# A change to a kernel

A Trainium2 kernel in Tile. Each change is traced through the code before it is run; then its result is given, and at the end why.

## The inputs

From the reference program:

~~~python
D_MODEL = 1024
BATCH = 1
SEQ = 512
DEPTH = 2
CHUNK = 64
N_META = 16
N_HEADS_A = 8
HEAD_DIM = 64
D_A = N_HEADS_A * HEAD_DIM
N_IDX_HEADS = 8
IDX_DIM = HEAD_DIM
TOPK_MAX = 256
POOL_WINDOWS = (2, 4, 8, 16)
N_POOL_GROUPS = len(POOL_WINDOWS)
D_B = D_MODEL // 2
POOL_GROUP_DIM = D_B // N_POOL_GROUPS
Q_BLOCK = 128
ROPE_THETA = 10000.0
EPS = 1e-6
NEG_INF = -1e30
IN_WIDTHS = (D_A, HEAD_DIM, HEAD_DIM, D_A, D_B, D_B, N_IDX_HEADS * IDX_DIM, IDX_DIM, N_IDX_HEADS, 2 * D_MODEL)
D_IN = sum(IN_WIDTHS)
kernel_name = 'hybrid_dsa_pool_gated_block'
_drawn_inputs = setup_inputs
def setup_inputs(seed: int = 0) -> dict:
    key = jax.random.key(seed)
    ks = jax.random.split(key, 12)
    def nrm(k, shape, scale):
        return scale * jax.random.normal(k, shape, jnp.float32)
    return {
        'x': nrm(ks[0], (BATCH, SEQ, D_MODEL), 1.0),
        'meta_tokens': nrm(ks[1], (N_META, D_MODEL), 1.0),
        'norm_gain': 1.0 + nrm(ks[2], (DEPTH, D_MODEL), 0.05),
        'w_in': nrm(ks[3], (DEPTH, D_MODEL, D_IN), D_MODEL ** -0.5),
        'q_norm_gain': 1.0 + nrm(ks[4], (DEPTH, HEAD_DIM), 0.05),
        'k_norm_gain': 1.0 + nrm(ks[5], (DEPTH, HEAD_DIM), 0.05),
        'pool_w': nrm(ks[6], (DEPTH, N_POOL_GROUPS, POOL_GROUP_DIM, POOL_GROUP_DIM), POOL_GROUP_DIM ** -0.5),
        'pool_b': nrm(ks[7], (DEPTH, D_B), 0.02),
        'pool_scale': 1.0 + nrm(ks[8], (DEPTH, D_B), 0.1),
        'w_branch_a': nrm(ks[9], (DEPTH, D_A, D_MODEL), D_A ** -0.5),
        'w_branch_b': nrm(ks[10], (DEPTH, D_B, D_MODEL), D_B ** -0.5),
        'w_out': nrm(ks[11], (DEPTH, D_MODEL, D_MODEL), D_MODEL ** -0.5),
    }
def setup_inputs(seed=0):
    import zlib
    import numpy as np
    out = dict(_drawn_inputs(seed))
    spreads = {}
    factors = {'q_norm_gain': 8.0, 'k_norm_gain': 8.0, 'pool_b': 6.016}
    for name, (base, spread) in spreads.items():
        noise = np.random.default_rng([zlib.crc32(name.encode()), seed]).standard_normal(out[name].shape)
        drawn = base * np.exp(spread * noise) if base else spread * noise
        out[name] = jnp.asarray(drawn.astype(out[name].dtype))
    for name, factor in factors.items():
        out[name] = (out[name] * factor).astype(out[name].dtype)
    return out
~~~

## The kernel

This version passes the check below. Parts that the changes do not touch are left out, as marked.

~~~python
from collections import deque
from contextlib import ExitStack
import concourse.bass as bass
import concourse.tile as tile
from concourse import mybir
from concourse._compat import with_exitstack
F32 = mybir.dt.float32
F32R = mybir.dt.float32r
AF = mybir.ActivationFunctionType
OP = mybir.AluOpType
AX = mybir.AxisListType
def mark(label):
    pass
D = 1024
KT = D // 128
T = 528
NM = 16
NH = 8
HD = 64
EPS = 1e-6
BIG = 1e30
TAKEN = -3e38
IDX_SCALE = (NH ** -0.5) * (HD ** -0.5)
TOK = [(0, 16), (16, 128), (144, 128), (272, 128), (400, 128)]
HB = 272
NCOL = 968
LB = 6
R_ATT = 1.0
FULL = 0.84
CAP = 3.0
W0, W1, W2 = 3, 0, 0
LAG0 = 4
LAG1 = 2
LAG2 = 2
LAG3 = 2
P0 = ()
NK = [144, 272, 400, 528]
KPARTS = [[(0, 256)], [(0, 272)], [(0, 400)], [(0, 272), (272, 256)]]
class Metered:
    def __init__(self, engine, cost):
        self.engine, self.cost, self.us = engine, cost, 0.0
    def __getattr__(self, name):
        fn = getattr(self.engine, name)
        def call(*a, **k):
            self.us += self.cost(name, *a)
            return fn(*a, **k)
        return call
def cols(ap):
    n = 1
    for d in ap.shape[1:]:
        n *= d
    return n
def pe_cost(name, out, a, b):
    if name == "transpose":
        return 0.056 if a.dtype == F32R else 0.107
    n = cols(b)
    if a.dtype == F32R:
        return (n if n >= 256 else 4 * n) / 2400
    return 4 * n / 2400 / (2 if out.shape[0] <= 64 else 1)
def dve_cost(name, out, a=None, *rest):
    if name == "memset":
        return 0.1
    n = max(cols(out), cols(a))
    return 0.1 + n * (0.00052 if name in ("tensor_copy", "tensor_scalar") else 0.00104)
@with_exitstack
def tile_block(ctx: ExitStack, tc: tile.TileContext, x, meta, w_in, pool_w, w_a, w_b, w_out, rows, hgain, c_tab, out):
# ... lines 67 to 69 left out
    one = ctx.enter_context(tc.tile_pool(name="one", bufs=1))
    wpool = ctx.enter_context(tc.tile_pool(name="wpool", bufs=2))
    tmp = ctx.enter_context(tc.tile_pool(name="tmp", bufs=2))
    psum = ctx.enter_context(tc.tile_pool(name="psum", bufs=4, space=bass.MemoryType.PSUM))
    ctx.enter_context(tc.manual_schedule(engines={mybir.EngineType.PE, mybir.EngineType.DVE}))
    def f(ap):
        return ap.bitcast(F32)
    BANKS = {"d": 3, "a": 4, "v": 1}
    def bank(tag, dt=F32):
        return psum.tile([128, 512], dt, tag=tag, name=tag, bufs=BANKS[tag])
    def w_rows(w, c0, cols):
        return w.rearrange("(k p) e -> p k e", p=128)[:, :, c0:c0 + cols]
    chunks = []
    for l in range(2):
        wi = w_rows(w_in[l], 0, w_in.shape[2])
        chunks.append([(wi[:, :, 512:640], 0), (wi[:, :, 2688:2816], 128)])
        order = [2176, 2432, 1664, 1920, 1408, 1152, 0, 640, 896, 256, 3784, 4040, 4296, 4552]
        chunks += [[(wi[:, :, c:c + 256], 0)] for c in order]
        chunks += [[(w_rows(w_b[l], c, 512), 0)] for c in (0, 512)]
        chunks += [[(wi[:, :, c:c + 256], 0)] for c in (2760, 3016, 3272, 3528)]
        chunks += [[(w_rows(w_a[l], c, 512), 0)] for c in (0, 512)]
        chunks += [[(w_rows(w_out[l], c, 256), 0)] for c in (0, 256, 512, 768)]
    W = {"load": 0, "prep": 0, "use": 0}
    raws, ready = {}, {}
    def w_load():
# ... lines 95 to 101 left out
        for s in range(2):
            r = wpool.tile([128, kt // 2, cols], F32, tag="raw", name="raw", bufs=3)
            for src, o in chunks[c]:
                nc.sync.dma_start(r[:, :, o:o + src.shape[2]], src[:, s * kt // 2:(s + 1) * kt // 2, :])
            raws[c].append(r)
    prep_q = deque()
    def w_prep_enqueue(eng=dve):
# ... lines 109 to 114 left out
        hi = wpool.tile([128, kt, cols], F32R, tag="whi", name="whi")
        lo = wpool.tile([128, kt, cols], F32R, tag="wlo", name="wlo")
        ready[c] = (hi, lo)
        def high(s):
            a, b = s * kt // 2, (s + 1) * kt // 2
            act.copy(hi[:, a:b], raws[c][s])
        def low(s):
            a, b = s * kt // 2, (s + 1) * kt // 2
            eng.tensor_sub(lo[:, a:b], raws[c][s], f(hi[:, a:b]))
            if s == 1:
                del raws[c]
                w_load()
        def second():
            low(0)
            high(1)
        prep_q.extend((lambda: high(0), second, lambda: low(1)))
    def flush_prep():
        while prep_q:
            prep_q.popleft()()
    def chunk(ahead=True):
        flush_prep()
        c = W["use"]
        W["use"] += 1
        if ahead:
            w_prep_enqueue()
        return ready.pop(c)
    pend = deque()
    fill = deque()
    count = [0]
    rate = [1]
    def later(fn, n=2):
        pend.append((count[0] + n, fn))
    def pump(n=1):
        for _ in range(n):
            while fill:
                try:
                    next(fill[0])
                    break
                except StopIteration:
                    fill.popleft()
    credit = [0.0]
    sel = deque()
    spare, seen = [0.0], [0.0, 0.0]
    def group_done():
        count[0] += 1
        due = [p for p in pend if p[0] <= count[0]]
        for p in due:
            pend.remove(p)
        for p in due:
            p[1]()
        if prep_q:
            prep_q.popleft()()
        credit[0] += rate[0]
        n = int(credit[0])
        credit[0] -= n
        pump(n)
        spare[0] += FULL * (pe.us - seen[0]) - (dve.us - seen[1])
        spare[0] = min(spare[0], CAP)
        seen[0], seen[1] = pe.us, dve.us
        while spare[0] > 0 and sel:
            before = dve.us
            try:
                next(sel[0])
            except StopIteration:
                sel.popleft()
            spare[0] -= dve.us - before
        seen[1] = dve.us
    def flush():
        while pend:
            pend.popleft()[1]()
    def drain():
        while fill:
            pump()
    warm = one.tile([128, 1], F32, name="warm")
    ones = one.tile([128, 1], F32, name="ones")
    dve.memset(ones, 1.0)
    act.activation(warm, ones, AF.Exp)
    idle = tmp.tile([128, 544], F32R, tag="L", name="idle", bufs=LB)
    gp.memset(f(idle), 0.0)
    gp.tensor_copy(idle[:, :512], f(idle[:, :512]))
    def spin(n):
        ps = bank("d")
        for _ in range(n):
            pe.matmul(ps[:, :512], idle[:, :128], idle[:, :512], start=True, stop=True)
    spin(W0)
    consts = one.tile([128, NCOL], F32, name="consts")
    par = one.tile([32, 128], F32, name="par")
    gains = one.tile([128, 2, 2, 64], F32, name="gains")
    xt = one.tile([128, 4, D], F32, tag="C", name="xt")
    mt = one.tile([16, D], F32, tag="Alo", name="mt")
# ... lines 205 to 216 left out
    ident = consts[:, 0:128]
# ... lines 218 to 222 left out
    identr = one.tile([128, 128], F32R, name="identr")
    act.copy(identr, ident)
    mhalf = one.tile([128, 1], F32, name="mhalf")
    dve.memset(mhalf, -0.5)
    parT = one.tile([128, 32], F32, name="parT")
    psc = one.tile([128, 8], F32, name="psc")
    res = one.tile([128, KT, T], F32, name="res")
    KK = one.tile([128, 2, T], F32R, name="KK")
    KI = {}
    V = one.tile([128, 4, 64], F32, name="V")
    VM = one.tile([16, 64], F32, name="VM")
    wab = one.tile([128, 4, NH], F32, name="wab")
    wsg = one.tile([128, 4, NH], F32, name="wsg")
    Cq = one.tile([128, 5, 64], F32, name="Cq")
    Sq = one.tile([128, 5, 64], F32, name="Sq")
    Ck = one.tile([128, 5, 64], F32, name="Ck")
    Sk = one.tile([128, 5, 64], F32, name="Sk")
    BV = one.tile([128, 4, 2, 64], F32, name="BV")
    def small(n, name):
        return tmp.tile([128, n], F32, tag=f"sm{n}", name=name, bufs=6)
    def tables(l):
        gk = tmp.tile([128, 64], F32, tag="gk", name="gk", bufs=1)
        gp.tensor_scalar(gk, gains[:, 1, l], -0.125, None, op0=OP.mult)
        gq = gains[:, 0, l]
        def bc(g):
            return g[:, None, :].to_broadcast([128, 5, 64])
        def sw(g):
            return g.rearrange("p (a d) -> p a d", a=2)[:, None, ::-1, :].to_broadcast([128, 5, 2, 32])
        s4 = stab.rearrange("p t (a d) -> p t a d", a=2)
        for tab, g, w in ((Ck, gk, Sk), (Cq, gq, Sq)):
            gp.tensor_tensor(tab, ctab, bc(g), op=OP.mult)
            gp.tensor_tensor(w.rearrange("p t (a d) -> p t a d", a=2), s4, sw(g), op=OP.mult)
    def inv_rms(o, i):
        if i is not None:
            gp.tensor_scalar(o, i, EPS, None, op0=OP.add)
        gp.tensor_tensor(o, o, mhalf[:o.shape[0], :1].to_broadcast(list(o.shape)), op=OP.pow)
    HT = {}
    def norm_half(l, hf, rstd, lag=1, pool=(1, 3, 5, 7)):
        a, n = (0, HB) if hf == 0 else (HB, T - HB)
        rb = bank("a")
        for t in ((0, 1, 2) if hf == 0 else (3, 4)):
            s, m = TOK[t]
            pe.transpose(rb[:, s - a:s - a + m], rstd[:m, t:t + 1].to_broadcast([m, 128]), ident[:m, :m])
        hi = one.tile([128, KT, n], F32R, tag=f"h{hf}hi", name=f"h{hf}hi")
        lo = one.tile([128, KT, n], F32R, tag=f"h{hf}lo", name=f"h{hf}lo")
        HT[hf] = (hi, lo)
        ts_ = {}
        for k in range(KT + lag):
            if k < KT:
                t = ts_[k] = tmp.tile([128, 544], F32, tag="L", name="t", bufs=LB)
                dve.scalar_tensor_tensor(t[:, :n], res[:, k, a:a + n], parT[:, l * 8 + k:l * 8 + k + 1], rb[:, :n],
                                         op0=OP.mult, op1=OP.mult)
                act.copy(hi[:, k], t[:, :n])
            if k >= lag:
                j = k - lag
                t = ts_.pop(j)
                (gp if j in pool else dve).tensor_sub(lo[:, j], t[:, :n], f(hi[:, j]))
    def tok_group(t, w):
        s, m = TOK[t]
        hf = 0 if t <= 2 else 1
        o = s - hf * HB
        hi, lo = HT[hf]
        ps = bank("d")
        for h in (hi, lo):
            for k in range(KT):
                pe.matmul(ps[:m, :256], h[:, k, o:o + m], w[0][:, k, :], start=k == 0 and h is hi, stop=False)
        for k in range(KT):
            pe.matmul(ps[:m, :256], hi[:, k, o:o + m], w[1][:, k, :], start=False, stop=k == KT - 1)
        return ps
    def tok_trio(w, mid):
        hi, lo = HT[0]
        pss = [bank("v"), bank("d"), bank("d")]
        first, last_ = range(KT // 2), range(KT // 2, KT)
        for a, b, ks in ((hi, w[0], first), (lo, w[0], first), (hi, w[0], last_), (lo, w[0], last_),
                         (hi, w[1], range(KT))):
            if a is hi and ks is last_:
                mid()
            for k in ks:
                for t in range(3):
                    s, m = TOK[t]
                    pe.matmul(pss[t][:m, :256], a[:, k, s:s + m], b[:, k, :], start=a is hi and b is w[0] and k == 0,
                              stop=b is w[1] and k == KT - 1)
        return pss
    def dense(w, mt_, hf, o, n, rhs, kt=KT):
        ps = bank("d")
        hi, lo = rhs
        wh, wl = w
        c = slice(mt_ * 128, (mt_ + 1) * 128)
        for k in range(kt):
            pe.matmul(ps[:, :n], wh[:, k, c], hi[:, k, o:o + n], start=k == 0, stop=False)
            pe.matmul(ps[:, :n], wh[:, k, c], lo[:, k, o:o + n], start=False, stop=False)
        for k in range(kt):
            pe.matmul(ps[:, :n], wl[:, k, c], hi[:, k, o:o + n], start=False, stop=k == kt - 1)
        return ps
    def swapped(ap, h):
        return ap.rearrange("p (h a d) -> p h a d", h=h, a=2)[:, :, ::-1, :]
    def kv_post(l, t, ps):
        s, m = TOK[t]
        p2 = ps[:m, :256].rearrange("p (g c) -> p g c", g=2)[:, :, 0:64]
        sq = tmp.tile([128, 64], F32, tag="tt", name="sq", bufs=6)
        ss = small(1, "ss")
        act.activation(sq[:m], ps[:m, 0:64], AF.Square, scale=HD ** -0.5, accum_out=ss[:m])
        rk = small(1, "rk")
        inv_rms(rk[:m], ss[:m])
        t1 = tmp.tile([128, HB], F32, tag="tt", name="t1", bufs=6)
        t2 = tmp.tile([128, HB], F32, tag="tt", name="t2", bufs=6)
        v1 = t1[:m, :128].rearrange("p (g d) -> p g d", g=2)
        for g, (C, S) in enumerate(((Ck, Sk), (ctab, stab))):
            dve.tensor_tensor(v1[:, g], p2[:, g], C[:m, t], op=OP.mult)
            dve.tensor_tensor(t2[:m, 64 * g:64 * g + 64].rearrange("p (a d) -> p a d", a=2),
                              p2[:, g].rearrange("p (a d) -> p a d", a=2)[:, ::-1, :],
                              S[:m, t].rearrange("p (a d) -> p a d", a=2), op=OP.mult)
        if t:
            act.activation(V[:, t - 1, :], ps[:, 64:128], AF.Copy, scale=0.5)
            act.activation(wab[:, t - 1], ps[:, 192:200], AF.Abs, scale=IDX_SCALE)
            act.activation(wsg[:, t - 1], ps[:, 192:200], AF.Sign, scale=-1.0 if t == 1 else 1.0)
        else:
            act.activation(VM, ps[:m, 64:128], AF.Copy, scale=0.5)
            def meta_values():
                rp = bank("a")
                pe.matmul(rp[:, :64], repl, VM, start=True, stop=True)
                for h in range(NH):
                    dve.tensor_scalar(BV[:, h // 2, h % 2, :], rp[:, :64], hmask[:, h:h + 1], None, op0=OP.mult)
            later(meta_values, 3)
        gp.tensor_tensor(t1[:m, :128], t1[:m, :128], t2[:m, :128], op=OP.add)
        def second():
            both = [v1[:, g, None, :].to_broadcast([m, 2, 64]) for g in range(2)]
            dve.tensor_scalar(d2[:, 0], both[0], rk[:m], None, op0=OP.mult)
            act.copy(d2[:, 1], both[1])
        d2 = t2[:m, :256].rearrange("p (g a d) -> p g a d", g=2, a=2)
        tp = []
        def trans():
            tp.append(bank("a"))
            for g in range(2):
                pe.transpose(tp[0][:, g * 128:g * 128 + m], t2[:m, g * 128:(g + 1) * 128], ident[:m, :m])
            for g, dst in enumerate((KK, KI[0])):
                act.copy(dst[:, 0, s:s + m], tp[0][:, g * 128:g * 128 + m])
        def low():
            for g, dst in enumerate((KK, KI[0])):
                dve.tensor_sub(dst[:, 1, s:s + m], tp[0][:, g * 128:g * 128 + m], f(dst[:, 0, s:s + m]))
        later(second, 1)
        later(trans, 2)
        later(low, 3)
    def q_post(t, ps, normed, dst):
        s, m = TOK[t]
        p3 = ps[:m, :256].rearrange("p (h d) -> p h d", h=4)
        t1 = tmp.tile([128, HB], F32, tag="tt", name="t1", bufs=6)
        t2 = tmp.tile([128, HB], F32, tag="tt", name="t2", bufs=6)
        v1 = t1[:m, :256].rearrange("p (h d) -> p h d", h=4)
        C, S = (Cq[:m, t], Sq[:m, t]) if normed else (ctab[:m, t], stab[:m, t])
        dve.tensor_tensor(v1, p3, C[:, None, :].to_broadcast([m, 4, 64]), op=OP.mult)
        dve.tensor_tensor(t2[:m, :256].rearrange("p (h a d) -> p h a d", h=4, a=2), swapped(ps[:m, :256], 4),
                          S.rearrange("p (a d) -> p a d", a=2)[:, None, :, :].to_broadcast([m, 4, 2, 32]), op=OP.mult)
        if normed:
            sq = tmp.tile([128, HB], F32, tag="tt", name="sq", bufs=6)
            act.activation(sq[:m, :256], ps[:m, :256], AF.Square, scale=HD ** -0.5)
            ss = small(4, "ss4")
            dve.tensor_reduce(ss[:m], sq[:m, :256].rearrange("p (h d) -> p h d", h=4), axis=AX.X, op=OP.add)
            rq = small(4, "rq")
            inv_rms(rq[:m], ss[:m])
        gp.tensor_tensor(t1[:m, :256], t1[:m, :256], t2[:m, :256], op=OP.add)
        qs = tmp.tile([128, 4, 128], F32R, tag="P", name="qs", bufs=3)
        def second():
            if normed:
                dve.tensor_tensor(v1, v1, rq[:m, :, None].to_broadcast([m, 4, 64]), op=OP.mult)
            act.copy(qs[:m, :, 0:64], v1)
        def third():
            dve.tensor_sub(qs[:m, :, 64:128], v1, f(qs[:m, :, 0:64]))
        def trans():
            tp = bank("a", F32R)
            for h in range(4):
                pe.transpose(tp[:, h * 128:h * 128 + m], qs[:m, h, :], identr[:m, :m])
            act.copy(dst, f(tp).rearrange("p (h c) -> p h c", h=4)[:, :, :m])
        later(second, 1)
        later(third, 2)
        later(trans, 3)
    SC = {}
    def index_steps(i, g, qS):
        n = NK[i]
        for hh in range(4):
            h = 4 * g + hh
            r = tmp.tile([128, 544], F32, tag="L", name="r", bufs=LB)
            for o, w in KPARTS[i]:
                ps = bank("a")
                pe.matmul(ps[:, :w], qS[:, hh, :], KI[0][:, 0, o:o + w], start=True, stop=False)
                pe.matmul(ps[:, :w], qS[:, hh, :], KI[0][:, 1, o:o + w], start=False, stop=True)
                e = min(w, n - o)
                act.activation(r[:, n - 1::-1] if i == 0 else r[:, o:o + e], ps[:, :e], AF.Relu,
                               scale=wab[:, i, h:h + 1])
            later(lambda h=h, r=r: accumulate(i, h, r), 1)
            yield
    def accumulate(i, h, r):
        n = NK[i]
        if h == 0:
            SC[i] = tmp.tile([128, n], F32, tag=f"sc{i}", name=f"sc{i}", bufs=1)
            dve.tensor_scalar(SC[i], r[:, :n], wsg[:, i, 0:1], 0.0, op0=OP.mult, op1=OP.add)
        else:
            dve.scalar_tensor_tensor(SC[i], r[:, :n], wsg[:, i, h:h + 1], SC[i], op0=OP.mult, op1=OP.add)
        if h == NH - 1:
            if i == 0:
# ... lines 423 to 425 left out
            if i % 2:
                sel.append(topk_steps([i - 1, i]))
    def topk_steps(tiles):
        for rnd in range(16):
            now = [i for i in tiles if i or rnd < 2]
            m8 = {}
            for i in now:
                m8[i] = small(8, "m8")
                dve.max(m8[i], SC[i])
            yield
            for i in now:
                dve.match_replace(SC[i], m8[i], SC[i], TAKEN)
            yield
        for i in tiles:
            dve.tensor_scalar(SC[i], SC[i], TAKEN, BIG, op0=OP.not_equal if i else OP.is_equal, op1=OP.mult)
            if i == 0:
                dve.memset(SC[0][0:64, 0:64], BIG)
        yield
    QS = {}
    SIL = {}
    split_q = []
    def attention(ensure):
        st, pvs, pms = {}, {}, {}
        def logits(u):
            i, j = divmod(u, 4)
            if j == 0:
                ensure(i)
                pms[i] = tmp.tile([128, NH, 16], F32, tag="pm", name="pm")
# ... lines 454 to 462 left out
        def soft(u):
# ... lines 464 to 466 left out
            L = {}
            for hh, pi, o, w, ps in st[u]:
                if pi == 0:
                    L[hh] = tmp.tile([128, 544], F32, tag="L", name="lt", bufs=LB)
# ... lines 471 to 477 left out
            st[u] = L, sm
        def scale(u):
            i, j = divmod(u, 4)
            n = NK[i]
            L, sm = st[u]
            rs = small(2, "rs")
            dve.reciprocal(rs, sm)
            for hh in range(2):
                act.activation(L[hh][:, 16:n], L[hh][:, 16:n], AF.Copy, scale=rs[:, hh:hh + 1])
                dve.tensor_scalar(pms[i][:, 2 * j + hh, :], L[hh][:, 0:16], rs[:, hh:hh + 1], None, op0=OP.mult)
            st[u] = L
        def turn(u):
            i = u // 4
            L = st[u]
            pts = []
            for b0 in range(1, i + 2, 2):
# ... lines 494 to 499 left out
                pt = tmp.tile([128, 4, 128], F32, tag="P", name="pt", bufs=3)
# ... lines 501 to 503 left out
        def values(u):
            i, j = divmod(u, 4)
            if j == 0:
                pvs[i] = bank("v")
            for bs, pt in st.pop(u):
                for x_, b in enumerate(bs):
                    for p in range(2):
                        pe.matmul(pvs[i][64 * p:64 * p + 64, j * 128:(j + 1) * 128], V[:, b - 1, :],
                                  pt[:, 2 * x_ + p, :], start=j == 0 and b == 1, stop=False, skip_group_check=True)
        def meta_turn(i):
            tp = bank("a")
            pe.transpose(tp[:, :128], pms[i].rearrange("p h c -> p (h c)"), ident)
            pt = tmp.tile([128, 128], F32, tag="ptm", name="ptm", bufs=1)
            act.copy(pt, tp[:, :128])
            pms[i] = pt
        def meta_values(i):
            for j in range(4):
                pe.matmul(pvs[i][:, j * 128:(j + 1) * 128], BV[:, j].rearrange("p a d -> p (a d)"), pms[i],
                          start=False, stop=True, skip_group_check=True)
        def gated(i):
            s = TOK[i + 1][0]
            dst = SIL["a"][:, :, s:s + 128]
            dve.tensor_tensor(dst, pvs[i].rearrange("p (a c) -> p a c", a=4), dst, op=OP.mult)
            split_q.append((s, 128))
# ... lines 528 to 546 left out
    def meta_attn(qm):
        ps = bank("a")
        q = qm.rearrange("p h c -> p (h c)")
        pe.matmul(ps[:, :16], q, KK[:, 0, 0:16], start=True, stop=False)
        pe.matmul(ps[:, :16], q, KK[:, 1, 0:16], start=False, stop=True)
        yield
        mn, sm = small(1, "mmn"), small(1, "msm")
        lt = tmp.tile([128, 544], F32, tag="L", name="lt", bufs=LB)
        dve.tensor_reduce(mn, ps[:, :16], axis=AX.X, op=OP.min)
        act.activation(lt[:, :16], ps[:, :16], AF.Exp, scale=-1.0, bias=mn, accum_out=sm)
        yield
        rs = small(1, "mrs")
        dve.reciprocal(rs, sm)
        dve.tensor_scalar(lt[:, :16], lt[:, :16], rs, None, op0=OP.mult)
        yield
        tp = bank("a")
        pe.transpose(tp[:16, :128], lt[:, :16], ident)
        pt = tmp.tile([128, 4, 2, 16], F32, tag="P", name="pt", bufs=3)
        act.copy(pt[:16], tp[:16, :128].rearrange("p (a b c) -> p a b c", a=4, b=2))
        yield
        pv = bank("v")
        for p in range(2):
            pe.matmul(pv[64 * p:64 * p + 64, :64], VM, pt[:16, :, p, :], start=True, stop=True)
        yield
        dst = SIL["a"][:, :, 0:16]
        dve.tensor_tensor(dst, pv[:, :64].rearrange("p (a c) -> p a c", a=4), dst, op=OP.mult)
        split_q.append((0, 16))
        yield
    ss0 = one.tile([128, 5], F32, name="ss0")
    rstd = one.tile([128, 5], F32, name="rstd0")
    dve.memset(ss0, 1.0)
    junk = one.tile([128, D], F32, tag="Ahi", name="junk")
    junk2 = one.tile([128, D], F32, tag="D", name="junk2")
    def x_half(hf):
        a, n = (0, HB) if hf == 0 else (HB, T - HB)
        ts_ = (0, 1, 2) if hf == 0 else (3, 4)
        for t in ts_:
            s, m = TOK[t]
            src = mt if t == 0 else xt[:, t - 1, :]
            if t:
                act.activation(junk[:m], src, AF.Square, scale=D ** -0.5, accum_out=ss0[:m, t:t + 1])
            else:
                dve.scalar_tensor_tensor(junk2[:m], src, 1.0 / D, src, op0=OP.mult, op1=OP.mult,
                                         accum_out=ss0[:m, t:t + 1])
        c = slice(0, 3) if hf == 0 else slice(3, 5)
        inv_rms(rstd[:, c], ss0[:, c])
        for t in ts_:
            s, m = TOK[t]
            src = mt if t == 0 else xt[:, t - 1, :]
            kk = KT if t == 0 else 4
            for k0 in range(0, KT, kk):
                tp = bank("v" if t == 0 else "a")
                for k in range(kk):
                    c = (k0 + k) * 128
                    pe.transpose(tp[:, k * m:(k + 1) * m], src[:, c:c + 128], ident[:m, :m])
                dve.tensor_copy(res[:, k0:k0 + kk, s:s + m], tp[:, :kk * m].rearrange("p (k c) -> p k c", k=kk))
    mark("start")
    x_half(0)
    tp = bank("d")
    pe.transpose(tp[:, :32], par, ident[:32, :32])
    dve.tensor_copy(parT, tp[:, :32])
    dve.tensor_scalar(psc, parT[:, 24:32], 0.5, None, op0=OP.mult)
    w_prep_enqueue(gp)
    flush_prep()
    spin(W1)
    norm_half(0, 0, rstd, LAG0, P0)
    spin(W2)
    def second_x():
        x_half(1)
        tables(0)
    hooks = {0: second_x, 1: lambda: norm_half(0, 1, rstd, LAG1)}
    for l in range(2):
        full = [(0, 0, HB, 0), (1, HB, T - HB, 0)]
        halves = full if l == 0 else [(0, 16, HB - 16, 16), (1, HB, T - HB, 0)]
        mark(f"{l}kv")
        wk = chunk()
        KI[0] = one.tile([128, 2, T], F32R, tag="C", name="KI")
        rate[0] = 3
        def index_queries(t, g, w):
            qi = tmp.tile([128, 4, 128], F32R, tag="B", name="qi", bufs=9)
            ps = tok_group(t, w)
            later(lambda: q_post(t, ps, False, qi), 1)
            later(lambda: fill.append(index_steps(t - 1, g, qi)), 6)
        pss = tok_trio(wk, hooks[0])
        flush_prep()
        w = chunk(ahead=False)
        for t in range(3):
            later(lambda t=t, ps=pss[t]: kv_post(l, t, ps), 1)
        group_done()
        hooks[1]()
        for what, t in (("q", 1), ("q", 2), ("k", 3), ("k", 4), ("q", 3), ("q", 4)):
            if what == "k":
                ps = tok_group(t, wk)
                later(lambda t=t, ps=ps: kv_post(l, t, ps), 1)
            else:
                index_queries(t, 0, w)
            group_done()
            if (what, t) == ("k", 4):
                w_prep_enqueue()
        mark(f"{l}qidx")
        w = chunk()
        for t in range(1, 5):
            index_queries(t, 1, w)
            group_done()
        if l == 0:
            qm = one.tile([128, NH, 16], F32R, name="qm")
        def queries(g):
            mark(f"{l}q")
            w = chunk()
            for t in range(0 if l == 0 else 1, 5):
                if t == 0:
                    dst = qm[:, 4 * g:4 * g + 4, :]
                else:
                    dst = QS[t - 1, g] = tmp.tile([128, 4, 128], F32R, tag="B", name="qq", bufs=9)
                ps = tok_group(t, w)
                later(lambda t=t, ps=ps, dst=dst: q_post(t, ps, True, dst), 1)
                group_done()
        mark(f"{l}gate_b")
        sb = one.tile([128, 4, T], F32, tag="D", name="silb")
        for c in range(2):
            w = chunk()
            for mi in range(2):
                j = 2 * c + mi
                for hf, a, n, o in halves:
                    ps = dense(w, mi, hf, o, n, HT[hf])
                    th = tmp.tile([128, HB], F32, tag="tt", name="th", bufs=6)
                    act.activation(th[:, :n], ps[:, :n], AF.Tanh, scale=0.5)
# ... lines 674 to 677 left out
        pw = one.tile([128, 4, 128], F32, tag="pw", name="pw")
        nc.sync.dma_start(pw, pool_w[l].rearrange("g c d -> c g d"))
        mhi = one.tile([128, 4, T], F32R, tag="Ahi", name="mhi")
        mlo = one.tile([128, 4, T], F32R, tag="Alo", name="mlo")
        def finish(j, u, cur):
            dve.scalar_tensor_tensor(cur[:, 16:544], cur[:, 16:544], 1.0 / (2 << j), u[:, 16:544], op0=OP.mult,
                                     op1=OP.subtract)
        def mix(j, u, pj, l=l, pw=pw, sb=sb, mhi=mhi, mlo=mlo, halves=halves):
            b = parT[:, 16 + 4 * l + j:17 + 4 * l + j]
            s = psc[:, 4 * l + j:4 * l + j + 1]
            pss = []
            for hf, a, n, o in halves:
                ps = bank("a")
                pe.matmul(ps[:, :n], pw[:, j, :], pj[:, 16 + a:16 + a + n], start=True, stop=True)
                pss.append(ps)
            def second():
                for (hf, a, n, o), ps in zip(halves, pss):
                    d = sb[:, j, a:a + n]
                    dve.scalar_tensor_tensor(d, ps[:, :n], b, d, op0=OP.add, op1=OP.mult)
                    act.activation(mhi[:, j, a:a + n], d, AF.Copy, scale=s)
            def third():
                for hf, a, n, o in halves:
                    dve.scalar_tensor_tensor(mlo[:, j, a:a + n], sb[:, j, a:a + n], s, f(mhi[:, j, a:a + n]),
                                             op0=OP.mult, op1=OP.subtract)
            later(second, 1)
            later(third, 2)
        drain()
        for c in (1, 0):
            w = chunk()
            for mi in (1, 0):
                j = 2 * c + mi
                u = tmp.tile([128, 544], F32, tag="L", name="u", bufs=LB)
                gp.memset(u[:, 0:16], 0.0)
                for hf, a, n, o in full:
                    ps = dense(w, mi, hf, o, n, HT[hf])
                    act.copy(u[:, 16 + a:16 + a + n], ps[:, :n])
                    group_done()
                cur, other = u, None
                for e in range(j + 1):
                    d = 1 << e
                    lo_ = 2 * d - 1
                    nxt = other if other is not None else tmp.tile([128, 544], F32, tag="L", name="us", bufs=LB)
                    gp.tensor_tensor(nxt[:, lo_:544], cur[:, lo_:544], cur[:, lo_ - d:544 - d], op=OP.add)
                    other = cur if cur is not u else None
                    cur = nxt
                gp.tensor_tensor(cur[:, 16:32], cur[:, 16:32], rect[:, j, :], op=OP.mult)
                later(lambda j=j, u=u, cur=cur: finish(j, u, cur), 2 + j // 2)
                later(lambda j=j, u=u, cur=cur: mix(j, u, cur), 3 + j // 2)
        queries(0)
        mark(f"{l}gate_a")
        sa = one.tile([128, 4, T], F32, tag="D", name="sila")
        SIL["a"] = sa
        for c in range(2):
            w = chunk()
            for mi in range(2):
                j = 2 * c + mi
                for hf, a, n, o in halves:
                    ps = dense(w, mi, hf, o, n, HT[hf])
                    th = tmp.tile([128, HB], F32, tag="tt", name="th", bufs=6)
                    act.activation(th[:, :n], ps[:, :n], AF.Tanh, scale=0.5)
                    later(lambda th=th, ps=ps, j=j, a=a, n=n: dve.scalar_tensor_tensor(
                        sa[:, j, a:a + n], th[:, :n], 1.0, ps[:, :n], op0=OP.add, op1=OP.mult), 1)
                    group_done()
        queries(1)
        if l == 0:
            tables(1)
        mark(f"{l}mergeb")
        zb = one.tile([128, KT, T], F32, tag="C", name="zb")
        ta = {}
        def merge(w, j0, dst):
            for mi in range(2):
                j = j0 + mi
                if dst is None:
                    ta[j] = tmp.tile([128, T], F32, tag="B", name="ta", bufs=9)
                for hf, a, n, o in halves:
                    ps = dense(w, mi, hf, o, n, HT[hf])
                    act.activation(ta[j][:, a:a + n] if dst is None else dst[:, j, a:a + n], ps[:, :n], AF.Tanh,
                                   scale=0.5)
                    group_done()
        w = chunk()
        merge(w, 0, zb)
        def attend():
            if l == 0:
                yield from meta_attn(qm)
            def ensure(i):
                while len(sel) > (1 if i < 2 else 0):
                    try:
                        next(sel[0])
                    except StopIteration:
                        sel.popleft()
            yield from attention(ensure)
        fill.append(attend())
        rate[0] = R_ATT
        for c in range(1, 4):
            merge(chunk(), 2 * c, zb)
        for c in range(2):
            w = chunk()
            for mi in range(4):
                j = 4 * c + mi
                for hf, a, n, o in halves:
                    ps = dense(w, mi, hf, a, n, (mhi, mlo), kt=4)
                    d = zb[:, j, a:a + n]
                    later(lambda d=d, ps=ps, n=n: dve.scalar_tensor_tensor(d, d, 1.0, ps[:, :n], op0=OP.add,
                                                                           op1=OP.mult), 1)
                    if hf:
                        group_done()
        ahi = one.tile([128, 4, T], F32R, tag="Ahi", name="ahi")
        alo = one.tile([128, 4, T], F32R, tag="Alo", name="alo")
        def splits():
            while split_q:
                a, n = split_q.pop(0)
                act.copy(ahi[:, :, a:a + n], sa[:, :, a:a + n])
                later(lambda a=a, n=n: dve.tensor_sub(alo[:, :, a:a + n], sa[:, :, a:a + n], f(ahi[:, :, a:a + n])), 1)
        mark(f"{l}mergea")
        for c in range(4):
            merge(chunk(), 2 * c, None)
            splits()
        drain()
        splits()
        flush()
        mark(f"{l}y_a")
        Z = {}
        for hf, a, n, o in halves:
            nn = HB if hf == 0 else T - HB
            Z[hf] = (one.tile([128, KT, nn], F32R, tag=f"h{hf}hi", name=f"z{hf}hi"),
                     one.tile([128, KT, nn], F32R, tag=f"h{hf}lo", name=f"z{hf}lo"))
        for c in range(2):
            w = chunk()
            for mi in range(4):
                j = 4 * c + mi
                for hf, a, n, o in halves:
                    ps = dense(w, mi, hf, a, n, (ahi, alo), kt=4)
                    d = ta[j][:, a:a + n]
                    dve.scalar_tensor_tensor(d, d, 1.0, ps[:, :n], op0=OP.add, op1=OP.mult)
                    dve.tensor_add(d, d, zb[:, j, a:a + n])
                    act.copy(Z[hf][0][:, j, o:o + n], d)
                    gp.tensor_sub(Z[hf][1][:, j, o:o + n], d, f(Z[hf][0][:, j, o:o + n]))
                    if hf:
                        group_done()
        mark(f"{l}w_out")
        if l == 0:
            sq = tmp.tile([128, 544], F32, tag="L", name="sqs", bufs=LB)
            mm = one.tile([128, 5], F32, name="msq")
            dve.memset(mm, 1.0)
            def out_group(w, mi, j, halves):
                for hf, a, n, o in halves:
                    ps = dense(w, mi, hf, o, n, Z[hf])
                    d = res[:, j, a:a + n]
                    dve.scalar_tensor_tensor(d, ps[:, :n], 0.5, d, op0=OP.mult, op1=OP.add)
                    if j == 0:
                        act.activation(sq[:, a:a + n], d, AF.Square, scale=D ** -0.5)
                    elif j < KT - 1:
                        t = tmp.tile([128, HB], F32, tag="tt", name="tq", bufs=6)
                        act.activation(t[:, :n], d, AF.Square, scale=D ** -0.5)
                        gp.tensor_tensor(sq[:, a:a + n], sq[:, a:a + n], t[:, :n], op=OP.add)
                    else:
                        t = last[hf] = tmp.tile([128, HB], F32, tag="tt", name="tl", bufs=6)
                        act.activation(t[:, :n], d, AF.Square, scale=D ** -0.5)
                    group_done()
            last = {}
            def stats(hf):
                sp = bank("a")
                for t in ((0, 1, 2) if hf == 0 else (3, 4)):
                    s, m = TOK[t]
                    o = s - hf * HB
                    pe.matmul(sp[:m, t:t + 1], sq[:, s:s + m], ones, start=True, stop=False)
                    pe.matmul(sp[:m, t:t + 1], last[hf][:, o:o + m], ones, start=False, stop=True)
                c = slice(0, 3) if hf == 0 else slice(3, 5)
                for m, cc in ((16, slice(0, 1)), (128, slice(1, 3))) if hf == 0 else ((128, c),):
                    dve.tensor_scalar(mm[:m, cc], sp[:m, cc], EPS, None, op0=OP.add)
                inv_rms(mm[:, c], None)
# ... lines 849 to 865 left out
        else:
            for c in range(4):
                w = chunk()
                for t in range(1, 5):
# ... lines 870 to 875 left out
                    rt = tmp.tile([128, HB], F32, tag="tt", name="rt", bufs=6)
# ... lines 877 to 883 left out
                    ot = tmp.tile([128, HB], F32, tag="tt", name="ot", bufs=6)
# ... lines 885 to 887 left out
_INS = ['x', 'meta_tokens', 'w_in', 'pool_w', 'w_branch_a', 'w_branch_b', 'w_out']
_OUT = (1, 512, 1024)
_INV_FREQ = [
# ... lines 891 to 894 left out
def _tables():
# ... lines 896 to 906 left out
    tab[:16, 192:320] = np.tile(np.eye(16), (1, 8))
# ... lines 908 to 912 left out
def kernel(**inputs):
# ... lines 914 to 922 left out
    for name, a in given:
        arrays[f"in_{name}_dram"] = a
        args.append(nc.dram_tensor(f"in_{name}_dram", a.shape, mybir.dt.from_np(a.dtype), kind="ExternalInput").ap())
    args.append(nc.dram_tensor("out_0_dram", _OUT, F32, kind="ExternalOutput").ap())
# ... lines 927 to 931 left out
~~~

## The check

Each version is built for the chip and then run in the instruction-level simulator with its race detector on. The run must end, and the outputs must be finite and agree with the reference within bounds. A version can fail by a data race, a semaphore race, a deadlock, NaN or inf, wrong values, a read of memory that it has not written, or a refusal by the build. The simulator fills memory that was never written with NaN and refuses most reads of bytes that still belong to an earlier tile. Tile gives a tile its slot at its first write; tiles of one tag take their slots in the order in which the code first writes them, while other ready work may be reordered; a deadlock over slots is found when the kernel is built.

## Change 1, to the kernel above

~~~diff
--- before.py
+++ after.py
@@ -25,14 +25,20 @@
 HB = 272
 NCOL = 968
 LB = 6
-R_ATT = 1.0
-FULL = 0.84
+R_ATT = (1.4, 1.4)
+FULL = 0.88
 CAP = 3.0
 W0, W1, W2 = 3, 0, 0
-LAG0 = 4
-LAG1 = 2
-LAG2 = 2
-LAG3 = 2
+LAG0 = 2
+LAG1 = 3
+LAG2 = 3
+LAG3 = 3
+FI = 6
+QN = 2
+MB = 1
+R_IDX = 3
+UF = 2
+QI = 2
 P0 = ()
 NK = [144, 272, 400, 528]
 KPARTS = [[(0, 256)], [(0, 272)], [(0, 400)], [(0, 272), (272, 256)]]
@@ -83,7 +89,8 @@
     for l in range(2):
         wi = w_rows(w_in[l], 0, w_in.shape[2])
         chunks.append([(wi[:, :, 512:640], 0), (wi[:, :, 2688:2816], 128)])
-        order = [2176, 2432, 1664, 1920, 1408, 1152, 0, 640, 896, 256, 3784, 4040, 4296, 4552]
+        mb = [3784, 4040, 4296, 4552]
+        order = [2176, 2432, 1664, 1920, 1408, 1152, *mb[:MB], 0, 640, 896, 256, *mb[MB:]]
         chunks += [[(wi[:, :, c:c + 256], 0)] for c in order]
         chunks += [[(w_rows(w_b[l], c, 512), 0)] for c in (0, 512)]
         chunks += [[(wi[:, :, c:c + 256], 0)] for c in (2760, 3016, 3272, 3528)]
@@ -155,6 +162,11 @@
     credit = [0.0]
     sel = deque()
     spare, seen = [0.0], [0.0, 0.0]
+    def half_done():
+        credit[0] += rate[0] / 2
+        n = int(credit[0])
+        credit[0] -= n
+        pump(n)
     def group_done():
         count[0] += 1
         due = [p for p in pend if p[0] <= count[0]]
@@ -164,10 +176,7 @@
             p[1]()
         if prep_q:
             prep_q.popleft()()
-        credit[0] += rate[0]
-        n = int(credit[0])
-        credit[0] -= n
-        pump(n)
+        half_done()
         spare[0] += FULL * (pe.us - seen[0]) - (dve.us - seen[1])
         spare[0] = min(spare[0], CAP)
         seen[0], seen[1] = pe.us, dve.us
@@ -286,6 +295,8 @@
         for h in (hi, lo):
             for k in range(KT):
                 pe.matmul(ps[:m, :256], h[:, k, o:o + m], w[0][:, k, :], start=k == 0 and h is hi, stop=False)
+                if h is lo and k == 3:
+                    half_done()
         for k in range(KT):
             pe.matmul(ps[:m, :256], hi[:, k, o:o + m], w[1][:, k, :], start=False, stop=k == KT - 1)
         return ps
@@ -309,6 +320,8 @@
         wh, wl = w
         c = slice(mt_ * 128, (mt_ + 1) * 128)
         for k in range(kt):
+            if k == 5:
+                half_done()
             pe.matmul(ps[:, :n], wh[:, k, c], hi[:, k, o:o + n], start=k == 0, stop=False)
             pe.matmul(ps[:, :n], wh[:, k, c], lo[:, k, o:o + n], start=False, stop=False)
         for k in range(kt):
@@ -345,24 +358,24 @@
                     dve.tensor_scalar(BV[:, h // 2, h % 2, :], rp[:, :64], hmask[:, h:h + 1], None, op0=OP.mult)
             later(meta_values, 3)
         gp.tensor_tensor(t1[:m, :128], t1[:m, :128], t2[:m, :128], op=OP.add)
+        ks = tmp.tile([128, 4, 128], F32R, tag="P", name="ks", bufs=3)
+        k4 = ks[:m].rearrange("p (g a) (b d) -> p g a b d", g=2, b=2)
+        b1 = v1[:, :, None, :].to_broadcast([m, 2, 2, 64])
         def second():
-            both = [v1[:, g, None, :].to_broadcast([m, 2, 64]) for g in range(2)]
-            dve.tensor_scalar(d2[:, 0], both[0], rk[:m], None, op0=OP.mult)
-            act.copy(d2[:, 1], both[1])
-        d2 = t2[:m, :256].rearrange("p (g a d) -> p g a d", g=2, a=2)
-        tp = []
+            dve.tensor_scalar(t1[:m, :64], t1[:m, :64], rk[:m], None, op0=OP.mult)
+            act.copy(k4[:, :, 0], b1)
+        def third():
+            dve.tensor_sub(k4[:, :, 1], b1, f(k4[:, :, 0]))
         def trans():
-            tp.append(bank("a"))
-            for g in range(2):
-                pe.transpose(tp[0][:, g * 128:g * 128 + m], t2[:m, g * 128:(g + 1) * 128], ident[:m, :m])
-            for g, dst in enumerate((KK, KI[0])):
-                act.copy(dst[:, 0, s:s + m], tp[0][:, g * 128:g * 128 + m])
-        def low():
-            for g, dst in enumerate((KK, KI[0])):
-                dve.tensor_sub(dst[:, 1, s:s + m], tp[0][:, g * 128:g * 128 + m], f(dst[:, 0, s:s + m]))
+            tp = bank("a", F32R)
+            for j in range(4):
+                pe.transpose(tp[:, j * 128:j * 128 + m], ks[:m, j, :], identr[:m, :m])
+            t4 = f(tp).rearrange("p (g j c) -> p g j c", g=2, j=2)
+            act.copy(KK[:, :, s:s + m], t4[:, 0, :, :m])
+            act.copy(KI[0][:, :, s:s + m], t4[:, 1, :, :m])
         later(second, 1)
-        later(trans, 2)
-        later(low, 3)
+        later(third, 2)
+        later(trans, 3)
     def q_post(t, ps, normed, dst):
         s, m = TOK[t]
         p3 = ps[:m, :256].rearrange("p (h d) -> p h d", h=4)
@@ -381,7 +394,10 @@
             rq = small(4, "rq")
             inv_rms(rq[:m], ss[:m])
         gp.tensor_tensor(t1[:m, :256], t1[:m, :256], t2[:m, :256], op=OP.add)
-        qs = tmp.tile([128, 4, 128], F32R, tag="P", name="qs", bufs=3)
+        if normed:
+            qs = tmp.tile([128, 544], F32R, tag="L", name="qs", bufs=LB)[:, :512].rearrange("p (h c) -> p h c", h=4)
+        else:
+            qs = tmp.tile([128, 4, 128], F32R, tag="P", name="qs", bufs=3)
         def second():
             if normed:
                 dve.tensor_tensor(v1, v1, rq[:m, :, None].to_broadcast([m, 4, 64]), op=OP.mult)
@@ -394,8 +410,8 @@
                 pe.transpose(tp[:, h * 128:h * 128 + m], qs[:m, h, :], identr[:m, :m])
             act.copy(dst, f(tp).rearrange("p (h c) -> p h c", h=4)[:, :, :m])
         later(second, 1)
-        later(third, 2)
-        later(trans, 3)
+        later(third, QN if normed else QI)
+        later(trans, QN + 1 if normed else QI + 1)
     SC = {}
     def index_steps(i, g, qS):
         n = NK[i]
@@ -621,12 +637,12 @@
         mark(f"{l}kv")
         wk = chunk()
         KI[0] = one.tile([128, 2, T], F32R, tag="C", name="KI")
-        rate[0] = 3
+        rate[0] = R_IDX
         def index_queries(t, g, w):
             qi = tmp.tile([128, 4, 128], F32R, tag="B", name="qi", bufs=9)
             ps = tok_group(t, w)
             later(lambda: q_post(t, ps, False, qi), 1)
-            later(lambda: fill.append(index_steps(t - 1, g, qi)), 6)
+            later(lambda: fill.append(index_steps(t - 1, g, qi)), FI)
         pss = tok_trio(wk, hooks[0])
         flush_prep()
         w = chunk(ahead=False)
@@ -721,8 +737,23 @@
                     other = cur if cur is not u else None
                     cur = nxt
                 gp.tensor_tensor(cur[:, 16:32], cur[:, 16:32], rect[:, j, :], op=OP.mult)
-                later(lambda j=j, u=u, cur=cur: finish(j, u, cur), 2 + j // 2)
-                later(lambda j=j, u=u, cur=cur: mix(j, u, cur), 3 + j // 2)
+                later(lambda j=j, u=u, cur=cur: finish(j, u, cur), UF + j // 2)
+                later(lambda j=j, u=u, cur=cur: mix(j, u, cur), UF + 1 + j // 2)
+        mark(f"{l}mergeb")
+        zb = one.tile([128, KT, T], F32, tag="C", name="zb")
+        ta = {}
+        def merge(w, j0, dst):
+            for mi in range(2):
+                j = j0 + mi
+                if dst is None:
+                    ta[j] = tmp.tile([128, T], F32, tag="B", name="ta", bufs=9)
+                for hf, a, n, o in halves:
+                    ps = dense(w, mi, hf, o, n, HT[hf])
+                    act.activation(ta[j][:, a:a + n] if dst is None else dst[:, j, a:a + n], ps[:, :n], AF.Tanh,
+                                   scale=0.5)
+                    group_done()
+        for c in range(MB):
+            merge(chunk(), 2 * c, zb)
         queries(0)
         mark(f"{l}gate_a")
         sa = one.tile([128, 4, T], F32, tag="D", name="sila")
@@ -739,26 +770,9 @@
                         sa[:, j, a:a + n], th[:, :n], 1.0, ps[:, :n], op0=OP.add, op1=OP.mult), 1)
                     group_done()
         queries(1)
-        if l == 0:
-            tables(1)
-        mark(f"{l}mergeb")
-        zb = one.tile([128, KT, T], F32, tag="C", name="zb")
-        ta = {}
-        def merge(w, j0, dst):
-            for mi in range(2):
-                j = j0 + mi
-                if dst is None:
-                    ta[j] = tmp.tile([128, T], F32, tag="B", name="ta", bufs=9)
-                for hf, a, n, o in halves:
-                    ps = dense(w, mi, hf, o, n, HT[hf])
-                    act.activation(ta[j][:, a:a + n] if dst is None else dst[:, j, a:a + n], ps[:, :n], AF.Tanh,
-                                   scale=0.5)
-                    group_done()
-        w = chunk()
-        merge(w, 0, zb)
+        mark(f"{l}attend")
+        merge(chunk(), 2 * MB, zb)
         def attend():
-            if l == 0:
-                yield from meta_attn(qm)
             def ensure(i):
                 while len(sel) > (1 if i < 2 else 0):
                     try:
@@ -766,9 +780,11 @@
                     except StopIteration:
                         sel.popleft()
             yield from attention(ensure)
+            if l == 0:
+                yield from meta_attn(qm)
         fill.append(attend())
-        rate[0] = R_ATT
-        for c in range(1, 4):
+        rate[0] = R_ATT[l]
+        for c in range(MB + 1, 4):
             merge(chunk(), 2 * c, zb)
         for c in range(2):
             w = chunk()
@@ -779,8 +795,7 @@
                     d = zb[:, j, a:a + n]
                     later(lambda d=d, ps=ps, n=n: dve.scalar_tensor_tensor(d, d, 1.0, ps[:, :n], op0=OP.add,
                                                                            op1=OP.mult), 1)
-                    if hf:
-                        group_done()
+                    group_done() if hf else half_done()
         ahi = one.tile([128, 4, T], F32R, tag="Ahi", name="ahi")
         alo = one.tile([128, 4, T], F32R, tag="Alo", name="alo")
         def splits():
@@ -789,6 +804,8 @@
                 act.copy(ahi[:, :, a:a + n], sa[:, :, a:a + n])
                 later(lambda a=a, n=n: dve.tensor_sub(alo[:, :, a:a + n], sa[:, :, a:a + n], f(ahi[:, :, a:a + n])), 1)
         mark(f"{l}mergea")
+        if l == 0:
+            tables(1)
         for c in range(4):
             merge(chunk(), 2 * c, None)
             splits()
~~~

### Trace

1. The diff, in order.
 - Constants: rates, lags, and new FI, QN, MB, R_IDX, UF, QI.
 - Weight order: column 3784 moves before column 0.
 - `half_done` pumps `fill` at half rate, inside `tok_group`, inside `dense` (k == 5), and in the w_b loop.
 - `kv_post`: new F32R tile `ks` (tag P), four F32R transposes into one "a" bank, two copies into KK and KI.
 - Normed `qs` moves from tag P to tag L.
 - `zb` (tag C), `ta` and `merge` move before `queries(0)`.
 - `meta_attn` runs after `attention`; `tables(1)` moves to mergea.

2. Do weights still match their consumers? After 1408 and 1152 come 3784, 0, 640, 896, 256, 4040, 4296, 4552. Consumers are `merge(chunk(), 0, zb)`, `queries(0)`, gate_a twice, `queries(1)`, `merge(chunk(), 2 * MB, zb)`, then c = 2, 3. So j pairs 0, 2, 4, 6 meet columns 3784, 4040, 4296, 4552. Still 14 entries. They match.

3. Pumping inside an accumulation group: at k == 5 the "d" bank is open. The visible fill steps take "a" and "v" banks only. The Trainium skill's PSUM page scopes `first_mm` clearing to the bank holding the output, so a start in "a" or "v" cannot clear the open "d" bits. `half_done` does not touch `count`, `pend` or `sel`, and no printed generator calls `dense` or `tok_group`, so none is re-entered. With kt=4, k == 5 is never reached; the w_b loop pumps explicitly.

4. Index timing in a layer. The trio closes as group 1; q1, q2, k3, k4, q3, q4 close as 2 to 7, qidx as 8 to 11, gate_b (l = 0) as 12 to 19. For q1, called at count 1, `q_post` is due at 2, `second` at 3, `third` at 4, `trans` at 5, and its index steps at 1 + 6 = 7. The last query is called at count 10, with `trans` at 14 and steps at 16. Every qi has its writes before its reads, mid-group pumps included.
 KI: trio tokens turn at 4, k3 at 7, k4 at 8. i = 0 reads columns 0 to 255 from 7 on; i = 2 reads up to 400 after 11; i = 3 reads 528 after 12. All are written.
 At three steps a group the 32 steps finish near group 18, before `drain()`. A step pumped mid-group has its accumulate due at that group's end, so r tiles in L are held for less time than before.

5. `ks` shapes. `ks[:m]` is [m,4,128]; `k4` is [m,g=2,a=2,b=2,64]; `k4[:, :, 0]` is [m,2,2,64], as is `b1`. Slot j = 2g + a holds hi or lo, duplicated over b. `tp` columns 0, 128, 256, 384 are K hi, K lo, index hi, index lo. `t4[:, 0, :, :m]` is [128,2,m] into `KK[:, :, s:s + m]`, and `t4[:, 1]` goes to KI. For t = 0, m = 16: only columns j*128 to j*128+15 are written and only `:m` is read. The bank is 4 × 128 × 4 = 2048 bytes, exactly one. `rk` scales `t1[:m, :64]`, which is v1[:, 0], the K half, before the copy; the index half stays unscaled. `identr` is written by `act.copy(identr, ident)` at setup. The new operands have a partition dimension plus at most three free ones; PE and ACT or DVE are the only engines on PSUM here.

6. Can tag P (3 slots) deadlock? Three `ks` are first written at count 2. q1's `qs` is a fourth at count 3, waiting for a `ks` transpose at count 4. Does anything before those transposes on PE or DVE need that `qs`? At 3 DVE carries the `ks` thirds and q2's `q_post`. At 4 `pend` is in insertion order: `meta_values`, the three `trans`, and only then q1's `third`. The transposes need `ks` from count 3 and "a" banks: one for `rp` and three for `tp`, four in all. No cycle.
 Next first writes: q2 at 4, ks3 at 5, ks4 at 6, qs3 at 7. Each tile turns two counts after its first write and its turn stands earlier in `pend`. Three slots suffice.

7. Tag tt (6 slots): three `kv_post` calls make sq, t1, t2 each. `t2` now ends at the gpsimd add rather than at the transpose; `t1` ends at `third`, count 3. Three t1 are held while q1's pair arrives at 2, five at most plus brief ones. q2's pair at count 3 follows the thirds.

8. Tag L (6 slots) with normed `qs`: a `qs` is written at `second` and freed at `trans`, two counts later, so about three live. Are u tiles still alive? The j = 2 `mix` is due at UF + 1 + 1 = 4 groups after its own loop end and j = 0 at 3; the moved merge supplies four groups first. After `queries(1)` the last `trans` falls at c + 4, while `merge(chunk(), 2 * MB, zb)` carries the count to c + 5 before `attend` is appended. That closes both the slot question and the read of QS. LAG 3 in `norm_half` holds four t tiles, five with `sq`. The calls for layer 1 are left out.

9. `zb` takes tag C from KI earlier. The last KI readers are index steps, all emitted by `drain()` before the pool chunks; accumulates read r only. `zb`'s first write follows. `sa` takes tag D after the last `mix` callbacks.

10. Tag B (9 slots): eight QS, then `ta`. `ta[1]` needs a QS freed by an earlier PE read, or PE could block through the "d" banks. At mergea the old code had pumped 12 + 8 = 20 steps, six of them meta in layer 0. Now it is 8 × 1.4 + 8 × 1.4 = 22.4, with meta last: at least 22 attention steps against 14 in layer 0, and 22 against 20 in layer 1. Attention is further along in both. Its step list is partly left out, but more progress only frees QS sooner.

11. `meta_attn` last: `qm`, KK columns 0:16 and VM are not rewritten until layer 1, and `drain()` precedes that. Its "v" bank follows the last `gated`; `SIL["a"][:, :, 0:16]` is split at the latest by the second `splits()` after `drain()`. `ensure` needs both `sel` entries; the index accumulates ended long before. `tables(1)` overwrites Cq and Sq after all layer 0 `q_post` calls and before layer 1's.

12. Weighing: no fault follows from the printed lines. The riskiest access is q1's `qs` waiting on a P slot held by `ks`; it is closed by `later(trans, 3)` of `kv_post` standing in `pend` before q1's `third`. The remaining risk is slot order inside the omitted attention and layer 1 norm lines. The forecast is a pass.

Verdict before the run: it passes the check (chance of passing: 84 in 100).

### Result

The version passed the check.

## Why change 1 passed

A near version deadlocked:

~~~text
DeadlockException: Deadlock detected!
Tile whi_3893 (needed by I-3923, InstTensorCopy from kernel.py::127) is waiting for a slot of tag 'whi' (without tag= or offset=, a tile's tag is its name) of pool 'wpool' (bufs=2); all of that tag's slots are held by whi_3517, whi_3697.
Tile ta_3699 (needed by I-3725, InstActivation from kernel.py::746) is waiting for a slot of tag 'B' of pool 'tmp' (bufs=9); all of that tag's slots are held by qq_2396, qq_2437, qq_2868, qq_2914, qq_2955, ta_3335, ta_3431, ta_3519, ta_3604.
[cut]
~~~

From that version to this one (the hunks that bear on the fault; 2 others are left out):

~~~diff
--- before.py
+++ after.py
@@ -26,6 +26,6 @@
 NCOL = 968
 LB = 6
-R_ATT = (1.1, 1.0)
-FULL = 0.84
+R_ATT = (1.4, 1.4)
+FULL = 0.88
 CAP = 3.0
 W0, W1, W2 = 3, 0, 0
@@ -35,6 +35,6 @@
 LAG3 = 3
 FI = 6
-QN = 4
-MB = 4
+QN = 2
+MB = 1
 R_IDX = 3
 UF = 2
@@ -163,4 +163,9 @@
     sel = deque()
     spare, seen = [0.0], [0.0, 0.0]
+    def half_done():
+        credit[0] += rate[0] / 2
+        n = int(credit[0])
+        credit[0] -= n
+        pump(n)
     def group_done():
         count[0] += 1
@@ -172,8 +177,5 @@
         if prep_q:
             prep_q.popleft()()
-        credit[0] += rate[0]
-        n = int(credit[0])
-        credit[0] -= n
-        pump(n)
+        half_done()
         spare[0] += FULL * (pe.us - seen[0]) - (dve.us - seen[1])
         spare[0] = min(spare[0], CAP)
@@ -317,4 +321,6 @@
         c = slice(mt_ * 128, (mt_ + 1) * 128)
         for k in range(kt):
+            if k == 5:
+                half_done()
             pe.matmul(ps[:, :n], wh[:, k, c], hi[:, k, o:o + n], start=k == 0, stop=False)
             pe.matmul(ps[:, :n], wh[:, k, c], lo[:, k, o:o + n], start=False, stop=False)
@@ -765,10 +771,7 @@
                     group_done()
         queries(1)
-        if l == 0:
-            tables(1)
         mark(f"{l}attend")
+        merge(chunk(), 2 * MB, zb)
         def attend():
-            if l == 0:
-                yield from meta_attn(qm)
             def ensure(i):
                 while len(sel) > (1 if i < 2 else 0):
@@ -778,7 +781,9 @@
                         sel.popleft()
             yield from attention(ensure)
+            if l == 0:
+                yield from meta_attn(qm)
         fill.append(attend())
         rate[0] = R_ATT[l]
-        for c in range(MB, 4):
+        for c in range(MB + 1, 4):
             merge(chunk(), 2 * c, zb)
         for c in range(2):
@@ -791,6 +796,5 @@
                     later(lambda d=d, ps=ps, n=n: dve.scalar_tensor_tensor(d, d, 1.0, ps[:, :n], op0=OP.add,
                                                                            op1=OP.mult), 1)
-                    if hf:
-                        group_done()
+                    group_done() if hf else half_done()
         ahi = one.tile([128, 4, T], F32R, tag="Ahi", name="ahi")
         alo = one.tile([128, 4, T], F32R, tag="Alo", name="alo")
~~~

The easiest place to break is tag "B" of pool `tmp`, with 9 slots. Eight `qq` query tiles hold slots until attention has read them, and eight `ta` tiles of mergea follow. Attention runs only when `pump` is called, so enough steps must be pumped before PE blocks through the "d" banks behind a `ta` that waits for its slot.

The near version had `MB = 4`, so every mergeb chunk was spent before `fill.append(attend())`. Its fifth `ta` came after 8 w_b groups and 8 mergea groups: 16 × 1.1 = 17 whole steps in layer 0, six of them `meta_attn`, leaving 11. At rate 1.0, layer 1 had 16. The message shows five `qq` and four `ta` holding all nine slots while `ta_3699` waits. The layer is not named; layer 0 is likely. The `whi` wait is likely a consequence.

Here `for c in range(MB + 1, 4)` puts 8 merge groups after the append, the rate is 1.4, and `meta_attn` comes last. By the same write 24 groups and one `half_done` have passed: 34.3, so 34 whole steps.

The rule, that a first write waits for a slot whose release depends on later code in the order, comes from the message and the stated Tile behaviour. How many steps free each `qq` lies partly in omitted lines.

The trace in hindsight. The forecast was right. Step 10 decided it: it found tag B and counted 20 steps in the old code against 22 before mergea. It rested on attention lines partly left out, and stopped at the start of mergea.

Step 3 is false in "`half_done` does not touch `count`, `pend` or `sel`". It calls `pump`, and the pumped `index_steps` appends to `pend` through `later`, while `ensure` advances and pops `sel`. Only `count` stays untouched.

Step 12 is false in calling q1's `qs` on tag P "the riskiest access". The near run deadlocked on tag B.

The pass settles the slot-order doubt of step 12 for this build, the omitted attention and layer 1 lines included. It settles nothing about the chip.

To carry over. When work that releases pool slots is pumped between other groups, and a change moves its start, rate or order, count the pumped steps before each first write of the tiles that need those slots, up to the last such tile.
